# A change to a kernel

A Trainium2 kernel in Tile for eight cores. Each change is traced through the code before it is run; then its result is given, and at the end why.

## The inputs

From the reference program:

~~~python
D_MODEL = 2048
BATCH = 1
SEQ = 256
DEPTH = 1
MEM_LEN = 256
HEAD_DIM = 128
CONV_WIDTH = D_MODEL // 2
ATTN_WIDTH = D_MODEL - CONV_WIDTH
N_ATTN_HEADS = ATTN_WIDTH // HEAD_DIM
CONV_KERNEL = 31
MOBA_BLOCK = 256
MOBA_TOPK = 3
MOBA_Q_CHUNK = 16
N_XATTN_HEADS = 4
XATTN_HEAD_DIM = 128
XATTN_WIDTH = N_XATTN_HEADS * XATTN_HEAD_DIM
D_FF = 5632
ROPE_THETA = 10000.0
RMS_EPS = 1e-6
LN_EPS = 1e-5
FFN_RES_SCALE = 0.5
IN_PROJ_WIDTH = 2 * CONV_WIDTH + 3 * ATTN_WIDTH
NEG_INF = -1e30
kernel_name = 'hybrid_conformer_moba_macaron_layer'
_drawn_inputs = setup_float32
def setup_float32(seed: int = 0) -> dict:
    key = jax.random.key(0)
    ks = jax.random.split(key, 26)
    L = DEPTH
    def w(k, shape, fan_in):
        return jax.random.normal(k, shape, jnp.float32) * (fan_in ** -0.5)
    def gain(k, n):
        return 1.0 + 0.05 * jax.random.normal(k, (L, n), jnp.float32)
    def small(k, shape):
        return 0.02 * jax.random.normal(k, shape, jnp.float32)
    return {
        'x': jax.random.normal(ks[0], (BATCH, SEQ, D_MODEL), jnp.float32),
        'mem': jax.random.normal(ks[1], (BATCH, MEM_LEN, D_MODEL), jnp.float32),
        'ffn1_pre_g': gain(ks[2], D_MODEL),
        'ffn1_w_gu': w(ks[3], (L, D_MODEL, 2 * D_FF), D_MODEL),
        'ffn1_w_down': w(ks[4], (L, D_FF, D_MODEL), D_FF),
        'ffn1_post_g': gain(ks[5], D_MODEL),
        'mix_pre_g': gain(ks[6], D_MODEL),
        'w_in': w(ks[7], (L, D_MODEL, IN_PROJ_WIDTH), D_MODEL),
        'conv_w_dw': w(ks[8], (L, CONV_KERNEL, CONV_WIDTH), CONV_KERNEL),
        'conv_b_dw': small(ks[9], (L, CONV_WIDTH)),
        'conv_ln_g': gain(ks[10], CONV_WIDTH),
        'conv_ln_b': small(ks[11], (L, CONV_WIDTH)),
        'w_out': w(ks[12], (L, CONV_WIDTH + ATTN_WIDTH, D_MODEL), CONV_WIDTH + ATTN_WIDTH),
        'mix_post_g': gain(ks[13], D_MODEL),
        'xattn_pre_g': gain(ks[14], D_MODEL),
        'mem_g': gain(ks[15], D_MODEL),
        'xattn_w_q': w(ks[16], (L, D_MODEL, XATTN_WIDTH), D_MODEL),
        'xattn_w_kv': w(ks[17], (L, D_MODEL, 2 * XATTN_WIDTH), D_MODEL),
        'xattn_w_o': w(ks[18], (L, XATTN_WIDTH, D_MODEL), XATTN_WIDTH),
        'xattn_post_g': gain(ks[19], D_MODEL),
        'ffn2_pre_g': gain(ks[20], D_MODEL),
        'ffn2_w_gu': w(ks[21], (L, D_MODEL, 2 * D_FF), D_MODEL),
        'ffn2_w_down': w(ks[22], (L, D_FF, D_MODEL), D_FF),
        'ffn2_post_g': gain(ks[23], D_MODEL),
    }
def setup_float32(seed=0):
    import zlib
    import numpy as np
    out = dict(_drawn_inputs(seed))
    spreads = {}
    factors = {'conv_ln_b': 4.165, 'ffn2_pre_g': 2.994, 'ffn2_post_g': 4.301}
    for name, (base, spread) in spreads.items():
        noise = np.random.default_rng([zlib.crc32(name.encode()), seed]).standard_normal(out[name].shape)
        drawn = base * np.exp(spread * noise) if base else spread * noise
        out[name] = __import__('jax').numpy.asarray(drawn.astype(out[name].dtype))
    for name, factor in factors.items():
        out[name] = (out[name] * factor).astype(out[name].dtype)
    return out
def setup_inputs():
    return {k: jnp.asarray(v).astype(jnp.bfloat16) for k, v in setup_float32(0).items()}
~~~

## The kernel

This version passes the check below.

~~~python
import numpy as np
import concourse.bass as bass
from concourse import mybir
from concourse.masks import make_identity
ALL = ("core_a", "core_b", "hbm")
P = 128
NCH = 16
FF = 704
BF = mybir.dt.bfloat16
F32 = mybir.dt.float32
AF = mybir.ActivationFunctionType
OP = mybir.AluOpType
AX = mybir.AxisListType
GROUPS = [list(range(8))]
WINDOW = 3
def input_shard_spec():
    return {
        "ffn1_w_down": (None, ALL, None),
        "ffn2_w_down": (None, ALL, None),
        "conv_w_dw": (None, None, ALL),
        "conv_b_dw": (None, ALL),
        "conv_ln_g": (None, ALL),
        "conv_ln_b": (None, ALL),
        "xattn_w_kv": (None, None, ALL),
    }
def _rope_tables():
    inv = 1.0 / (10000.0 ** (np.arange(0, 128, 2, dtype=np.float32) / np.float32(128)))
    ang = np.arange(256, dtype=np.float32)[:, None] * inv[None, :].astype(np.float32)
    c, s = np.cos(ang).T.astype(np.float32), np.sin(ang).T.astype(np.float32)
    t = np.zeros((128, 2, 256), np.float32)
    t[:64, 0], t[64:, 0] = c, c
    t[:64, 1], t[64:, 1] = s, -s
    return t
def kernel(tc, ins, outs):
    nc = tc.nc
    out = outs[0]
    PE, ACT, DVE, POOL, SP = nc.tensor, nc.scalar, nc.vector, nc.gpsimd, nc.sync
    pid = SP.partition_id()
    rope_dram = nc.inline_tensor(_rope_tables(), "rope_tables")
    SYNC = mybir.DependencyInfo(mybir.DependencyClass.Sync, mybir.DependencyReason.DATA)
    import contextlib
    with contextlib.ExitStack() as es:
        pool = es.enter_context(tc.sbuf_pool(name="per", bufs=1))
        tmp = es.enter_context(tc.sbuf_pool(name="tmp", bufs=1))
        pp = es.enter_context(tc.psum_pool(name="pp", bufs=1))
        def T(shape, dt, name, **k):
            return pool.tile(shape, dt, name=name, **k)
        def PS(shape, dt=F32, tag="big"):
            return pp.tile(shape, dt, name="ps_" + tag, tag=tag, bufs={"big": 6, "sm": 2}[tag])
        ACT.preload_act_table_set("natural_log_exp_and_others")
        loads = []
        plan = []
        def S(t, fn):
            plan.append((t, len(plan), fn))
        def run_plan():
            for _, _, fn in sorted(plan, key=lambda e: e[:2]):
                fn()
            plan.clear()
        def L(dst, src):
            d = SP.dma_start(out=dst, in_=src)
            if len(loads) >= WINDOW:
                tc.add_manual_dep(d.ins, loads[-WINDOW].ins.name, SYNC, reason="pace")
            loads.append(d)
        g1a = T([16, P], BF, "g1a")
        ACT.dma_start(out=g1a[:], in_=ins["ffn1_pre_g"][0].rearrange("(c p) -> c p", p=P))
        xin = [T([P, 2048], BF, f"xin{h}") for h in range(2)]
        for q in range(2):
            for h in range(2):
                L(xin[h][:, q * 1024:(q + 1) * 1024], ins["x"][0, h * P:(h + 1) * P, q * 1024:(q + 1) * 1024])
        def gu_tiles(n):
            w = ins[f"ffn{n}_w_gu"][0].rearrange("k (two n) -> k two n", two=2)
            ts = []
            for c in range(NCH):
                t = T([P, 2, FF], BF, f"wgu_{n}_{c}", tag=f"wgu{c}")
                L(t[:], w[c * P:(c + 1) * P, :, bass.ds(pid * FF, FF)])
                ts.append(t)
            return ts
        def dn_tiles(n):
            w = ins[f"ffn{n}_w_down"][0]
            ts = [None] * 6
            for k in (4, 5, 0, 1, 2, 3):
                t = wd5 if k == 5 else T([P, 2048], BF, f"wd_{n}_{k}", tag=f"wd{k}")
                if k < 5:
                    for q in range(2):
                        L(t[:, q * 1024:(q + 1) * 1024], w[k * P:(k + 1) * P, q * 1024:(q + 1) * 1024])
                elif n == 1:
                    POOL.memset(t[0:64, :], 0.0)
                    L(t[64:128, :], w[640:704, :])
                ts[k] = t
            return ts
        wd5 = T([P, 2048], BF, "wd5")
        hT = T([P, 6, 256], BF, "hT")
        DVE.memset(hT[0:64, 5, :], 0.0)
        wgu1 = gu_tiles(1)
        wd1 = dn_tiles(1)
        xo = T([32, 2048], BF, "xo", tag="U0")
        for h in range(2):
            L(xo[h * 16:(h + 1) * 16, :], ins["x"][0, bass.ds(pid * 16 + h * P, 16), :])
        rope = T([P, 2, 256], F32, "rope")
        L(rope[:], rope_dram[:, :, :])
        win_d = ins["w_in"][0].rearrange("k (s n) -> k s n", s=5)
        win = []
        for c in range(NCH):
            t = T([P, 5, P], BF, f"win{c}", tag=f"win{c}")
            L(t[:], win_d[c * P:(c + 1) * P, :, bass.ds(pid * P, P)])
            win.append(t)
        wo = T([P, 2, 2048], BF, "wo")
        for s in (1, 0):
            L(wo[:, s, :], ins["w_out"][0, bass.ds(pid * P + s * 1024, P), :])
        memin = [T([P, 2048], BF, f"memin{h}", tag=f"xin{h}") for h in range(2)]
        for h in range(2):
            for q in range(2):
                L(memin[h][:, q * 1024:(q + 1) * 1024], ins["mem"][0, h * P:(h + 1) * P, q * 1024:(q + 1) * 1024])
        wkv = T([P, NCH, P], BF, "wkv", tag="wkv")
        wkv_d = ins["xattn_w_kv"][0].rearrange("(c p) n -> p c n", p=P)
        for q in range(4):
            L(wkv[:, q * 4:(q + 1) * 4, :], wkv_d[:, q * 4:(q + 1) * 4, :])
        wxo = [T([P, 2048], BF, f"wxo{q}", tag=("xin0", "xin1", "wqa", "wkv")[q]) for q in range(4)]
        wxo_d = ins["xattn_w_o"][0].rearrange("(c p) n -> p c n", p=P)
        wqt = [T([P, 512], BF, f"wq{c}", tag=f"win{c}") for c in range(NCH)]
        wq_d = ins["xattn_w_q"][0].rearrange("(c p) n -> p c n", p=P)
        L(wxo[2][:], wxo_d[:, 2, :])
        for c in range(NCH):
            L(wqt[c][:], wq_d[:, c, :])
        for q in (0, 1, 3):
            L(wxo[q][:], wxo_d[:, q, :])
        wgu2 = gu_tiles(2)
        wd2 = dn_tiles(2)
        ident = T([P, P], BF, "ident")
        make_identity(nc, ident[:])
        g1 = T([P, P], BF, "g1")
        g2 = T([64, P], BF, "g2")
        vecs = ["ffn1_pre_g", "ffn1_post_g", "mix_pre_g", "mix_post_g", "xattn_pre_g", "xattn_post_g", "ffn2_pre_g", "ffn2_post_g"]
        for i, v in enumerate(vecs):
            POOL.dma_start(out=g1[i * 16:(i + 1) * 16, :], in_=ins[v][0].rearrange("(c p) -> c p", p=P))
        DVE.memset(g2[:], 0.0)
        POOL.dma_start(out=g2[0:16, :], in_=ins["mem_g"][0].rearrange("(c p) -> c p", p=P))
        POOL.dma_start(out=g2[16:47, :], in_=ins["conv_w_dw"][0])
        POOL.dma_start(out=g2[47:48, :], in_=ins["conv_b_dw"][:, :])
        POOL.dma_start(out=g2[48:49, :], in_=ins["conv_ln_g"][:, :])
        POOL.dma_start(out=g2[49:50, :], in_=ins["conv_ln_b"][:, :])
        ones_d = T([P, P], BF, "ones_d")
        DVE.memset(ones_d[:], 1.0 / 2048)
        ones_f = T([P, P], F32, "ones_f")
        DVE.memset(ones_f[:], 1.0)
        ones_8 = T([8, P], F32, "ones_8")
        DVE.memset(ones_8[:], 1.0 / 1024)
        eps_r = T([P, 1], F32, "eps_r")
        DVE.memset(eps_r[:], 1e-6)
        mask = T([P, P], BF, "mask")
        DVE.memset(mask[:], 0.0)
        POOL.affine_select(out=mask[:], in_=mask[:], pattern=[[-1, P]], compare_op=OP.is_ge, fill=-1e30, base=0, channel_multiplier=1)
        gX = T([P, NCH], F32, "gX")
        pst = PS([P, 16], BF, "sm")
        PE.transpose(pst[:], g1a[:], ident[0:16, 0:16])
        DVE.tensor_copy(gX[:], pst[:])
        def bc_tok(g, n=16):
            return g.unsqueeze(2).broadcast_to([P, NCH, n])
        def bc_chunk(r):
            return r.unsqueeze(1).broadcast_to([P, NCH, 16])
        def rows_T(rows, g, dst, q, tag="sm"):
            pt = PS([P, 4, 256], BF, tag)
            for j in range(4):
                c = q * 4 + j
                for h in range(2):
                    PE.transpose(pt[:, j, h * P:(h + 1) * P], rows[h][:, c * P:(c + 1) * P], ident[:])
            for j in range(4):
                c = q * 4 + j
                if j % 2:
                    ACT.activation(dst[:, c, :], pt[:, j, :], AF.Copy, scale=g[:, c:c + 1])
                else:
                    DVE.tensor_scalar(dst[:, c, :], pt[:, j, :], g[:, c:c + 1], None, op0=OP.mult)
        def rows_rms(rows, rB, h, t):
            def squares():
                ss = tmp.tile([P, 2], F32, name="ss", bufs=2)
                for q in range(2):
                    s = slice(q * 1024, (q + 1) * 1024)
                    junk = tmp.tile([P, 1024], BF, name="junk", tag="gl_s", bufs=2)
                    if q == 0:
                        ACT.activation(junk[:], rows[h][:, s], AF.Square, accum_out=ss[:, 0:1])
                    else:
                        DVE.scalar_tensor_tensor(junk[:], rows[h][:, s], 1.0, rows[h][:, s], op0=OP.mult, op1=OP.mult, accum_out=ss[:, 1:2])
                st = tmp.tile([P, 1], F32, name="sst", bufs=2)
                DVE.tensor_tensor(st[:], ss[:, 0:1], ss[:, 1:2], op=OP.add)
                rs = tmp.tile([P, 1], F32, name="rs1", bufs=2)
                ACT.activation(rs[:], st[:], AF.Ln, bias=eps_r[:], scale=1.0 / 2048)
                ACT.activation(rs[:], rs[:], AF.Exp, scale=-0.5)
                dg = tmp.tile([P, P], F32, name="dgr", bufs=2)
                DVE.tensor_scalar(dg[:], ident[:], rs[:], None, op0=OP.mult)
                S_[h] = dg
            def spread():
                pr = PS([P, P], F32, "sm")
                PE.matmul(pr[:], lhsT=ones_f[:], rhs=S_[h][:], start=True, stop=True)
                DVE.tensor_copy(rB[:, h * P:(h + 1) * P], pr[:])
            S_ = [None, None]
            S(t, squares)
            S(t + 3, spread)
        def sigmoid(e, g):
            ACT.activation(e, g, AF.Exp, scale=-1.0)
            ACT.activation(e, e, AF.Ln, bias=1.0)
            ACT.activation(e, e, AF.Exp, scale=-1.0)
        class GateUp:
            def __init__(self, w, rhs, rB, h):
                self.w, self.rhs, self.rB, self.h = w, rhs, rB, h
                self.banks = [PS([P, 2, 2, P]) for _ in range(3)]
                self.started = set()
            def mm(self, j, c):
                r = self.banks[j // 2][:, j % 2]
                w = self.w
                if j < 5:
                    for u in range(2):
                        st = j // 2 not in self.started
                        self.started.add(j // 2)
                        PE.matmul(r[:, u, :], lhsT=w[c][:, u, j * P:(j + 1) * P], rhs=self.rhs(c), start=st, stop=(c == NCH - 1), skip_group_check=True)
                else:
                    assert 2 in self.started
                    for u in range(2):
                        PE.matmul(r[u * 64:(u + 1) * 64, 0, :], lhsT=w[c][:, u, 640:704], rhs=self.rhs(c), start=False, stop=(c == NCH - 1), skip_group_check=True, tile_position=(0, u * 64))
            def k_major(self, c):
                for j in (4, 0, 1, 2, 3):
                    self.mm(j, c)
            def m_major(self, c0, ts):
                for t, b in zip(ts, (2, 0, 1)):
                    def step(b=b):
                        for j in (2 * b, 2 * b + 1):
                            for c in range(0 if j == 5 else c0, NCH):
                                self.mm(j, c)
                        self.evac(b)
                    S(t, step)
            def evac(self, b):
                r = self.banks[b]
                gs = tmp.tile([P, 2, 2, P], F32, name="gl_s", tag="gl_s", bufs=2)
                gc = tmp.tile([P, 2, P], F32, name="gl_g", bufs=2)
                e = tmp.tile([P, 2, P], F32, name="gl_e", bufs=2)
                cols = slice(self.h * P, (self.h + 1) * P)
                hTb = hT[:, 2 * b:2 * b + 2, cols]
                rB = self.rB
                if b < 2:
                    DVE.tensor_tensor(gs[:].rearrange("p a b t -> p (a b) t"), r[:].rearrange("p a b t -> p (a b) t"), rB.unsqueeze(1).broadcast_to([P, 4, P]), op=OP.mult)
                    DVE.tensor_scalar(gc[:], gs[:, :, 0, :], -40.0, None, op0=OP.max)
                    sigmoid(e[:], gc[:])
                    flush()
                    DVE.tensor_tensor(gs[:, :, 1, :], gc[:], gs[:, :, 1, :], op=OP.mult)
                    fins.append(lambda: DVE.tensor_tensor(hTb, gs[:, :, 1, :], e[:], op=OP.mult))
                else:
                    DVE.tensor_tensor(gs[:, 0], r[:, 0], rB.unsqueeze(1).broadcast_to([P, 2, P]), op=OP.mult)
                    DVE.tensor_tensor(gs[:, 1, 0, :], r[:, 1, 0, :], rB, op=OP.mult)
                    DVE.tensor_scalar(gc[:, 0, :], gs[:, 0, 0, :], -40.0, None, op0=OP.max)
                    DVE.tensor_scalar(gc[64:128, 1, :], gs[0:64, 1, 0, :], -40.0, None, op0=OP.max)
                    sigmoid(e[:, 0, :], gc[:, 0, :])
                    sigmoid(e[64:128, 1, :], gc[64:128, 1, :])
                    flush()
                    DVE.tensor_tensor(gs[:, 0, 1, :], gc[:, 0, :], gs[:, 0, 1, :], op=OP.mult)
                    DVE.tensor_tensor(gs[64:128, 1, 1, :], gc[64:128, 1, :], gs[64:128, 1, 0, :], op=OP.mult)
                    def fin():
                        DVE.tensor_tensor(hTb[:, 0, :], gs[:, 0, 1, :], e[:, 0, :], op=OP.mult)
                        DVE.tensor_tensor(hTb[64:128, 1, :], gs[64:128, 1, 1, :], e[64:128, 1, :], op=OP.mult)
                    fins.append(fin)
        fins = []
        def flush():
            while fins:
                fins.pop(0)()
        Y = [None, None]
        def new_Y(h, nm):
            Y[h] = T([P, 8, NCH, 16], BF, f"Y{h}_{nm}", tag=f"Y{h}")
            return Y[h]
        evac_flip = [0]
        def evac_Y(y, m0, ps, on=None):
            o = y[:, :, m0:m0 + 4, :].rearrange("p s m t -> p m s t")
            i = ps[:].rearrange("p (m s t) -> p m s t", m=4, s=8)
            evac_flip[0] ^= 1
            if on is None and evac_flip[0]:
                DVE.tensor_copy(o, i)
            else:
                ACT.copy(o, i)
        def down(w, hT, h, y, t, tag="big", on=None, order=(4, 5, 0, 1, 2, 3)):
            def group(q, ks):
                for j in range(4):
                    m = q * 4 + j
                    for k in ks:
                        PE.matmul(pd[q][:, j * P:(j + 1) * P], lhsT=w[k][:, m * P:(m + 1) * P], rhs=hT[:, k, h * P:(h + 1) * P],
                                  start=(j == 0 and k == order[0]), stop=(k == order[-1]), skip_group_check=True)
            pd = [None] * 4
            def early(q):
                pd[q] = PS([P, 512], F32, tag)
                group(q, order[:4])
            def late(q):
                group(q, order[4:])
                evac_Y(y(), q * 4, pd[q], on)
            def whole(q):
                pd[q] = PS([P, 512], F32, tag)
                group(q, order)
                evac_Y(y(), q * 4, pd[q], on)
            S(t, lambda: early(0))
            S(t + 1.0, lambda: early(1))
            S(t + 2.1, lambda: late(0))
            S(t + 2.6, lambda: late(1))
            S(t + 3.2, lambda: whole(2))
            S(t + 4.8, lambda: whole(3))
        def reduce_scatter(h, y, nm):
            R = T([P, NCH, 16], BF, f"R{h}_{nm}", tag=f"R{h}")
            with tc.collective(replica_groups=GROUPS, shared_outs=[R[:].rearrange("p c t -> p (c t)")], shared_ins=[y[:].rearrange("p s c t -> p s (c t)")], sems=1, stream=f"s{h}") as cc:
                src, dst = y[:].rearrange("p s c t -> p s (c t)"), R[:].rearrange("p c t -> p (c t)")
                inc = cc.remote_dma_broadcast_einops(dst, src, remote_sem=cc.sems[0], reduce="R p S n -> S p n", op=OP.add)
                cc.wait_inc(cc.sems[0], inc, acquire=[dst], acquire_for_writing=[src])
            return R
        def all_gather(h, u, nm, rv=None):
            U = T([P, 8, NCH, 16], BF, f"U{h}_{nm}", tag=f"U{h}")
            dst, src = U[:].rearrange("p r c t -> p r (c t)"), u[:].rearrange("p c t -> p (c t)")
            if rv is None:
                with tc.collective(replica_groups=GROUPS, shared_outs=[dst], sems=1, stream=f"s{h}") as cc:
                    inc = cc.remote_dma_broadcast_einops(dst, src, remote_sem=cc.sems[0], repeat="R p n -> S p R n")
                    cc.wait_inc(cc.sems[0], inc, acquire=[dst])
                return U
            rB = T([P, 8, 16], F32, f"rB{h}_{nm}", tag=f"rB{h}")
            with tc.collective(replica_groups=GROUPS, shared_outs=[dst, rB[:]], sems=2, stream=f"s{h}") as cc:
                inc = cc.remote_dma_broadcast_einops(dst, src, remote_sem=cc.sems[0], repeat="R p n -> S p R n")
                inc2 = cc.remote_dma_broadcast_einops(rB[:], rv[:], remote_sem=cc.sems[1], repeat="R p n -> S p R n")
                cc.wait_inc(cc.sems[0], inc, acquire=[dst])
                cc.wait_inc(cc.sems[1], inc2, acquire=[rB[:]])
            return U, rB[:].rearrange("p r t -> p (r t)")
        class Stats:
            def __init__(self, h):
                self.h = h
            def squares(self, v):
                self.sq = tmp.tile([P, NCH, 16], BF, name=f"st_sq{self.h}")
                ACT.activation(self.sq[:], v, AF.Square)
            def sums(self):
                self.ps = PS([P, 16], F32, "sm")
                for c in range(NCH):
                    PE.matmul(self.ps[:], lhsT=ones_d[:], rhs=self.sq[:, c, :], start=(c == 0), stop=(c == NCH - 1))
            def rsqrt(self):
                self.sums()
                r = tmp.tile([P, 16], F32, name=f"st_r{self.h}", bufs=2)
                ACT.activation(r[:], self.ps[:], AF.Ln, bias=eps_r[:])
                ACT.activation(r[:], r[:], AF.Exp, scale=-0.5)
                self.r = r
        def post_norm(y, gname, hprev, nm, h, t, done, pre=None):
            st = Stats(h)
            def first():
                st.squares(y())
                st.t1 = tmp.tile([P, NCH, 16], F32, name=f"pn_t1{h}", tag=f"wa{h}")
                DVE.tensor_tensor(st.t1[:], y(), bc_tok(GV[gname]), op=OP.mult)
            def last():
                hn = T([P, NCH, 16], F32, f"hres{h}_{nm}", tag=f"hres{h}_{'ab'[ord(nm) % 2]}")
                t2 = tmp.tile([P, NCH, 16], F32, name=f"pn_t2{h}", tag=f"wb{h}")
                DVE.tensor_tensor(t2[:], st.t1[:], bc_chunk(st.r[:]), op=OP.mult)
                DVE.tensor_tensor(hn[:], t2[:], hprev(), op=OP.add)
                u = None
                if pre is not None:
                    u = tmp.tile([P, NCH, 16], BF, name=f"pr_u{h}")
                    DVE.tensor_tensor(u[:], hn[:], bc_tok(GV[pre]), op=OP.mult)
                done(hn, u)
            S(t, first)
            S(t + 0.5, st.rsqrt)
            S(t + 1.2, last)
        def pre_scale(v, h, t, done):
            st = Stats(h)
            S(t, lambda: st.squares(v()))
            S(t + 0.5, st.rsqrt)
            S(t + 0.9, lambda: done(st.r))
        xT = T([P, NCH, 256], BF, "xT", tag="xT")
        rBx = T([P, 256], F32, "rBx", tag="rB_rows")
        for q in range(4):
            S(1 + q, lambda q=q: rows_T(xin, gX, xT, q, "big" if q < 2 else "sm"))
        for h in range(2):
            rows_rms(xin, rBx, h, 9.0 + h)
        gA = GateUp(wgu1, lambda c: xT[:, c, 0:P], rBx[:, 0:P], 0)
        gB = GateUp(wgu1, lambda c: xT[:, c, P:256], rBx[:, P:256], 1)
        tk = 7.3
        def K(g, c):
            nonlocal tk
            S(tk, lambda: g.k_major(c))
            tk += 0.66
        nb = 0
        for c in range(12):
            K(gA, c)
            if c % 3 != 2:
                K(gB, nb)
                nb += 1
        for c in range(nb, 11):
            K(gB, c)
        gA.m_major(12, (23.6, 25.5, 26.6))
        gB.m_major(11, (27.7, 29.7, 37.5))
        S(30.5, flush)
        S(38.3, flush)
        gT = T([P, 8, NCH], F32, "gT")
        g2T = T([P, 64], F32, "g2T")
        GV = {v: gT[:, i, :] for i, v in enumerate(vecs)}
        GV["mem_g"] = g2T[:, 0:16]
        conv_b, ln_g, ln_b = g2T[:, 47:48], g2T[:, 48:49], g2T[:, 49:50]
        diag = T([P, 31, P], BF, "diag")
        def gains():
            pst = PS([P, P], BF, "sm")
            PE.transpose(pst[:], g1[:], ident[:])
            DVE.tensor_copy(gT[:].rearrange("p a b -> p (a b)"), pst[:])
            for i in (1, 7):
                DVE.tensor_scalar(gT[:, i, :], gT[:, i, :], 0.5, None, op0=OP.mult)
            pst = PS([P, 64], BF, "sm")
            PE.transpose(pst[:], g2[:], ident[0:64, 0:64])
            DVE.tensor_copy(g2T[:], pst[:])
        S(14, gains)
        def diags():
            for k in range(31):
                DVE.tensor_scalar(diag[:, k, :], ident[:], g2T[:, 16 + k:17 + k], None, op0=OP.mult)
        S(14.5, diags)
        h0 = [T([P, NCH, 16], F32, f"h0_{h}", tag=f"hres{h}_a") for h in range(2)]
        def own_rows():
            pt = PS([P, NCH, 32], BF, "sm")
            for c in range(NCH):
                PE.transpose(pt[:, c, :], xo[:, c * P:(c + 1) * P], ident[0:32, 0:32])
            for h in range(2):
                DVE.tensor_copy(h0[h][:], pt[:, :, h * 16:(h + 1) * 16])
        S(38.0, own_rows)
        h1, h2, h3 = [None, None], [None, None], [None, None]
        U1, U2 = [None, None], [None, None]
        Rs = [None, None]
        uu, rr_ = [None, None], [None, None]
        def ffn_down(w, hT, h, t, tag, nm):
            S(t - 0.01, lambda: new_Y(h, nm))
            down(w, hT, h, lambda: Y[h], t, tag, "act" if tag == "sm" else None)
            def rs():
                Rs[h] = reduce_scatter(h, Y[h], nm)
            S(t + 6.6, rs)
        def into_mixer(h, t):
            def done(hn, u):
                h1[h], uu[h] = hn, u
            post_norm(lambda: Rs[h][:], "ffn1_post_g", lambda: h0[h][:], "1", h, t, done, "mix_pre_g")
            def ag(r):
                U1[h] = all_gather(h, uu[h], "m", r)
            pre_scale(lambda: h1[h][:], h, t + 2.0, ag)
        ffn_down(wd1, hT, 0, 31.0, "sm", "f1")
        ffn_down(wd1, hT, 1, 38.8, "big", "f1")
        S(47.0, lambda: L(wd5[64:128, :], ins["ffn2_w_down"][0, 640:704, :]))
        into_mixer(0, 41.2)
        into_mixer(1, 49.0)
        ybuf = T([P, 30 + 256], BF, "ybuf")
        DVE.memset(ybuf[:, 0:30], 0.0)
        kT = T([P, 256], BF, "kT")
        qT = T([P, 256], BF, "qT")
        Vn = T([P, 2, P], BF, "Vn")
        scale = float(P) ** -0.5
        mixT = [T([P, 2, P], BF, f"mixT{h}") for h in range(2)]
        def mixer(h, t):
            t0 = h * P
            c_ = {}
            def ht(shape, dt, name, tag=None):
                c_[name] = tmp.tile(shape, dt, name=f"{name}{h}", tag=f"{tag or name}{h}")
                return c_[name]
            def win_conv(c0):
                if c0 == 0:
                    c_["psG"] = PS([P, 2, P])
                for c in range(c0, c0 + 8):
                    for s in (1, 0):
                        PE.matmul(c_["psG"][:, s, :], lhsT=win[c][:, s, :], rhs=U1[h][0][:, :, c, :], start=(c == 0 and s == 1), stop=(c == NCH - 1), skip_group_check=True)
            def win_qkv(c0):
                if c0 == 0:
                    c_["psA"] = PS([P, 3, P])
                for c in range(c0, c0 + 8):
                    for s in (0, 1, 2):
                        PE.matmul(c_["psA"][:, s, :], lhsT=win[c][:, 2 + s, :], rhs=U1[h][0][:, :, c, :], start=(c == 0 and s == 0), stop=(c == NCH - 1), skip_group_check=True)
            def conv_glu():
                rB = U1[h][1]
                gs = ht([P, 2, P], F32, "cv_s", "wa")
                DVE.tensor_tensor(gs[:], c_["psG"][:], rB.unsqueeze(1).broadcast_to([P, 2, P]), op=OP.mult)
                gc = ht([P, P], F32, "cv_g")
                DVE.tensor_scalar(gc[:], gs[:, 1, :], -40.0, None, op0=OP.max)
                sigmoid(gc[:], gc[:])
                rr = ht([P, 2, P], F32, "rr", "wb")
                DVE.tensor_tensor(rr[:], rope[:, :, t0:t0 + P], rB.unsqueeze(1).broadcast_to([P, 2, P]), op=OP.mult)
                DVE.tensor_tensor(ybuf[:, 30 + t0:30 + t0 + P], gc[:], gs[:, 0, :], op=OP.mult)
            def conv():
                c_["pc"] = PS([P, P])
                for k in range(31):
                    PE.matmul(c_["pc"][:], lhsT=diag[:, k, :], rhs=ybuf[:, t0 + k:t0 + k + P], start=(k == 0), stop=(k == 30))
            def roping():
                psA, rr = c_["psA"], c_["rr"]
                m1 = ht([P, 2, P], F32, "rp1", "wc")
                DVE.tensor_tensor(m1[:], psA[:, 0:2, :], rr[:, 0:1, :].broadcast_to([P, 2, P]), op=OP.mult)
                m2 = ht([P, 2, P], F32, "rp2")
                for a, b in ((0, 64), (64, 0)):
                    DVE.tensor_tensor(m2[a:a + 64], psA[b:b + 64, 0:2, :], rr[b:b + 64, 1:2, :].broadcast_to([64, 2, P]), op=OP.mult)
                DVE.tensor_tensor(qT[:, t0:t0 + P], m1[:, 0, :], m2[:, 0, :], op=OP.add)
                DVE.tensor_tensor(kT[:, t0:t0 + P], m1[:, 1, :], m2[:, 1, :], op=OP.add)
                DVE.tensor_tensor(ht([P, P], BF, "vT")[:], psA[:, 2, :], U1[h][1], op=OP.mult)
            def conv_out():
                yc = ht([P, 2, P], F32, "yc")
                ACT.activation(yc[:, 1, :], c_["pc"][:], AF.Square, bias=conv_b)
                DVE.tensor_scalar(yc[:, 0, :], c_["pc"][:], conv_b, None, op0=OP.add)
            nk = (h + 1) * P
            def scores():
                c_["pS"] = PS([P, nk])
                PE.matmul(c_["pS"][:], lhsT=qT[:, t0:t0 + P], rhs=kT[:, 0:nk], start=True, stop=False, skip_group_check=True)
                PE.matmul(c_["pS"][:, t0:t0 + P], lhsT=ident[:], rhs=mask[:], start=False, stop=True, skip_group_check=True)
                c_["pv"] = PS([P, P], BF, "sm")
                PE.transpose(c_["pv"][:], c_["vT"][:], ident[:])
                ACT.copy(Vn[:, h, :], c_["pv"][:])
            def conv_stats():
                c_["pstat"] = PS([1, 256], F32)
                PE.matmul(c_["pstat"][:], lhsT=ones_f[:, 0:1], rhs=c_["yc"][:].rearrange("p a b -> p (a b)"), start=True, stop=True)
            def softmax():
                pS = c_["pS"]
                mx = ht([P, 1], F32, "mx")
                DVE.reduce_max(mx[:], pS[:], axis=AX.X)
                nb = ht([P, 1], F32, "nb")
                DVE.tensor_scalar(nb[:], mx[:], -scale, None, op0=OP.mult)
                stl = T([1, 256], F32, f"stl{h}")
                DVE.tensor_copy(stl[:], c_["pstat"][:])
                c_["ST"] = ST = T([8, 256], F32, f"ST{h}")
                with tc.collective(replica_groups=GROUPS, shared_outs=[ST[:]], sems=1, stream=f"s{h}") as cc:
                    inc = cc.remote_dma_broadcast_einops(ST[:], stl[:], remote_sem=cc.sems[0], repeat="R p n -> S (R p) n")
                    cc.wait_inc(cc.sems[0], inc, acquire=[ST[:]])
                pr = ht([P, nk], F32, "prb", "wb")
                sm = ht([P, 1], F32, "sm_")
                ACT.activation(pr[:], pS[:], AF.Exp, bias=nb[:], scale=scale, accum_out=sm[:])
                rc = ht([P, 1], F32, "rc")
                DVE.reciprocal(rc[:], sm[:])
                DVE.tensor_scalar(ht([P, nk], BF, "pnb")[:], pr[:], rc[:], None, op0=OP.mult)
            def probs_T():
                c_["pT"] = pT = PS([P, 2, P], BF, "sm")
                for b in range(h + 1):
                    PE.transpose(pT[:, b, :], c_["pnb"][:, b * P:(b + 1) * P], ident[:])
                DVE.tensor_copy(ht([P, 2, P], BF, "pTs")[:, 0:h + 1, :], pT[:, 0:h + 1, :])
            def values():
                pO = PS([P, P])
                for b in range(h + 1):
                    PE.matmul(pO[:], lhsT=Vn[:, b, :], rhs=c_["pTs"][:, b, :], start=(b == 0), stop=(b == h))
                ACT.copy(mixT[h][:, 1, :], pO[:])
            def norm():
                pM = PS([P, 2, P], F32, "sm")
                PE.matmul(pM[:].rearrange("p a b -> p (a b)"), lhsT=ones_8[:], rhs=c_["ST"][:], start=True, stop=True)
                mu2 = ht([P, P], F32, "mu2")
                ACT.activation(mu2[:], pM[:, 0, :], AF.Square)
                xc = ht([P, P], F32, "lnxc", "wc")
                DVE.tensor_tensor(xc[:], c_["yc"][:, 0, :], pM[:, 0, :], op=OP.subtract)
                var = ht([P, P], F32, "lnvar")
                DVE.scalar_tensor_tensor(var[:], mu2[:], -1.0, pM[:, 1, :], op0=OP.mult, op1=OP.add)
                DVE.tensor_scalar(var[:], var[:], 0.0, 1e-5, op0=OP.max, op1=OP.add)
                ACT.activation(var[:], var[:], AF.Ln)
                ACT.activation(var[:], var[:], AF.Exp, scale=-0.5)
                DVE.tensor_scalar(xc[:], xc[:], ln_g, None, op0=OP.mult)
                DVE.tensor_tensor(xc[:], xc[:], var[:], op=OP.mult)
                DVE.tensor_scalar(xc[:], xc[:], ln_b, -40.0, op0=OP.add, op1=OP.max)
                sigmoid(var[:], xc[:])
                DVE.tensor_tensor(mixT[h][:, 0, :], xc[:], var[:], op=OP.mult)
            pw = [None] * 4
            def wout(q, ss):
                if 1 in ss:
                    pw[q] = PS([P, 512])
                for s in ss:
                    for j in range(4):
                        m = q * 4 + j
                        PE.matmul(pw[q][:, j * P:(j + 1) * P], lhsT=wo[:, s, m * P:(m + 1) * P], rhs=mixT[h][:, s, :], start=(j == 0 and s == 1), stop=(s == 0), skip_group_check=True)
                if 0 in ss:
                    evac_Y(Y[h], q * 4, pw[q])
            def rs():
                Rs[h] = reduce_scatter(h, Y[h], "m")
            S(t, lambda: win_conv(0))
            S(t + 1.0, lambda: win_conv(8))
            S(t + 2.1, lambda: win_qkv(0))
            S(t + 2.2, conv_glu)
            S(t + 3.7, lambda: win_qkv(8))
            S(t + 5.3, conv)
            S(t + 5.4, roping)
            S(t + 7.45, scores)
            S(t + 7.5, conv_out)
            S(t + 8.0, conv_stats)
            S(t + 8.1, softmax)
            S(t + 9.3, probs_T)
            S(t + 9.9, values)
            S(t + 10.3, lambda: new_Y(h, "m"))
            for q in range(2):
                S(t + 10.4 + q * 0.2, lambda q=q: wout(q, (1,)))
            S(t + 11.0, norm)
            for q in range(2):
                S(t + 13.6 + q * 0.2, lambda q=q: wout(q, (0,)))
            for q in range(2, 4):
                S(t + 13.8 + q * 0.2, lambda q=q: wout(q, (1, 0)))
            S(t + 15.5, rs)
        memT = T([P, NCH, 256], BF, "memT", tag="xT")
        KV = T([P, 8, 256], BF, "KV")
        Vx = T([P, 2, 4, P], BF, "Vx")
        rBm = T([P, 256], F32, "rBm", tag="rB_rows")
        def memory(t):
            for q in range(4):
                S(t + q, lambda q=q: rows_T(memin, GV["mem_g"], memT, q))
            for h in range(2):
                rows_rms(memin, rBm, h, t + 3.5 + 0.5 * h)
            def kv():
                psk = PS([P, 256], F32)
                for c in range(NCH):
                    PE.matmul(psk[:], lhsT=wkv[:, c, :], rhs=memT[:, c, :], start=(c == 0), stop=(c == NCH - 1))
                kvo = T([P, 256], BF, "kvo")
                DVE.tensor_tensor(kvo[:], psk[:], rBm[:], op=OP.mult)
                with tc.collective(replica_groups=GROUPS, shared_outs=[KV[:]], sems=1, stream="k") as cc:
                    inc = cc.remote_dma_broadcast_einops(KV[:], kvo[:], remote_sem=cc.sems[0], repeat="R p n -> S p R n")
                    cc.wait_inc(cc.sems[0], inc, acquire=[KV[:]])
            def vt():
                for mb in range(2):
                    pv = PS([P, 4, P], BF, "sm")
                    for a in range(4):
                        PE.transpose(pv[:, a, :], KV[:, 4 + a, mb * P:(mb + 1) * P], ident[:])
                    DVE.tensor_copy(Vx[:, mb], pv[:])
            S(t + 7.4, kv)
            S(t + 11.0, vt)
        def xattn(h, t):
            c_ = {}
            def ht(shape, dt, name, tag=None):
                c_[name] = tmp.tile(shape, dt, name=f"{name}{h}", tag=f"{tag or name}{h}")
                return c_[name]
            def done(hn, u):
                h2[h], uu[h] = hn, u
            def setr(r):
                rr_[h] = r
            post_norm(lambda: Rs[h][:], "mix_post_g", lambda: h1[h][:], "2", h, t, done, "xattn_pre_g")
            pre_scale(lambda: h2[h][:], h, t + 1.9, setr)
            def queries(as_):
                if 0 in as_:
                    c_["pq"] = PS([P, 4, 16])
                for a in as_:
                    for c in range(NCH):
                        PE.matmul(c_["pq"][:, a, :], lhsT=wqt[c][:, a * P:(a + 1) * P], rhs=uu[h][:, c, :], start=(a == 0 and c == 0), stop=(c == NCH - 1), skip_group_check=True)
            def scores():
                q = ht([P, 4, 32], BF, "xq")
                DVE.memset(q[:], 0.0)
                DVE.tensor_tensor(q[:, :, 0:16], c_["pq"][:], rr_[h][:].unsqueeze(1).broadcast_to([P, 4, 16]), op=OP.mult)
                c_["pS"] = pS = PS([P, 256])
                for a in range(4):
                    PE.matmul(pS[a * 32:(a + 1) * 32, :], lhsT=q[:, a, :], rhs=KV[:, a, :], start=True, stop=True, tile_position=(0, a * 32), skip_group_check=True)
            def softmax():
                pS = c_["pS"]
                mx = ht([P, 1], F32, "xmx")
                DVE.reduce_max(mx[:], pS[:], axis=AX.X)
                nb = ht([P, 1], F32, "xnb")
                DVE.tensor_scalar(nb[:], mx[:], -scale, None, op0=OP.mult)
                pr = ht([P, 256], F32, "xpr", "wa")
                sm = ht([P, 1], F32, "xsm")
                ACT.activation(pr[:], pS[:], AF.Exp, bias=nb[:], scale=scale, accum_out=sm[:])
                rc = ht([P, 1], F32, "xrc")
                DVE.reciprocal(rc[:], sm[:])
                DVE.tensor_scalar(ht([P, 256], BF, "xpn")[:], pr[:], rc[:], None, op0=OP.mult)
            def probs_T():
                pT = PS([P, 2, P], BF, "sm")
                for b in range(2):
                    PE.transpose(pT[:, b, :], c_["xpn"][:, b * P:(b + 1) * P], ident[:])
                DVE.tensor_copy(ht([P, 2, P], BF, "xpTs")[:], pT[:])
            def values():
                pO = PS([P, 4, 16], F32, "sm")
                first = True
                for a in range(4):
                    for b in range(2):
                        PE.matmul(pO[:, a, :], lhsT=Vx[:, b, a, :], rhs=c_["xpTs"][:, b, a * 32:a * 32 + 16], start=first, stop=(b == 1), skip_group_check=True)
                        first = False
                DVE.tensor_copy(ht([P, 4, 16], BF, "xo_")[:], pO[:])
            def project():
                c_["py"] = py = PS([P, NCH, 16], F32)
                first = True
                for m in range(NCH):
                    for a in range(4):
                        PE.matmul(py[:, m, :], lhsT=wxo[a][:, m * P:(m + 1) * P], rhs=c_["xo_"][:, a, :], start=first, stop=(a == 3), skip_group_check=True)
                        first = False
            def done3(hn, u):
                h3[h], uu[h] = hn, u
            def ag(r):
                U2[h] = all_gather(h, uu[h], "f2", r)
            S(t + 2.0, lambda: queries((0, 1)))
            S(t + 2.7, lambda: queries((2, 3)))
            S(t + 4.2, scores)
            S(t + 5.0, softmax)
            S(t + 6.4, probs_T)
            S(t + 7.0, values)
            S(t + 7.5, project)
            post_norm(lambda: c_["py"][:], "xattn_post_g", lambda: h2[h][:], "3", h, t + 9.3, done3, "ffn2_pre_g")
            pre_scale(lambda: h3[h][:], h, t + 11.3, ag)
        mixer(0, 46.0)
        mixer(1, 54.0)
        memory(57.0)
        xattn(0, 65.5)
        xattn(1, 74.5)
        def ffn2_up(h, t):
            c_ = {}
            def start():
                U, rB = U2[h]
                g = c_["g"] = GateUp(wgu2, lambda c: U[:, :, c, :], rB, h)
                tail.mm, tail.evac = g.mm, g.evac
            tail = GateUp.__new__(GateUp)
            S(t - 0.01, start)
            for c in range(8):
                S(t + c * 0.66, lambda c=c: c_["g"].k_major(c))
            tail.m_major(8, (t + 5.3, t + 7.8, t + 10.0))
            S(t + 12.5, flush)
        def finish(h, t):
            c_ = {}
            def done(hn, u):
                c_["ub"] = ub = tmp.tile([P, NCH, 16], BF, name=f"pr_u{h}")
                DVE.tensor_copy(ub[:], hn[:])
            post_norm(lambda: Rs[h][:], "ffn2_post_g", lambda: h3[h][:], "4", h, t, done)
            def ag():
                c_["U"] = all_gather(h, c_["ub"], "fin")
            def back():
                c_["Uc"] = Uc = T([P, NCH, 8, 16], BF, f"Uc{h}", tag=f"Y{h}")
                DVE.tensor_copy(Uc[:], c_["U"][:].rearrange("p r c t -> p c r t"))
                of = T([P, 2048], BF, f"of{h}", tag=f"xin{h}")
                for q in range(4):
                    pt = PS([P, 4, P], BF, "sm")
                    for j in range(4):
                        PE.transpose(pt[:, j, :], Uc[:, q * 4 + j].rearrange("p r t -> p (r t)"), ident[:])
                    if q % 2:
                        ACT.copy(of[:, q * 512:(q + 1) * 512], pt[:].rearrange("p a b -> p (a b)"))
                    else:
                        DVE.tensor_copy(of[:, q * 512:(q + 1) * 512], pt[:].rearrange("p a b -> p (a b)"))
                SP.dma_start(out=out[0, h * P:(h + 1) * P, :], in_=of[:])
            S(t + 2.2, ag)
            S(t + 5.0, back)
        ffn2_up(0, 83.0)
        ffn_down(wd2, hT, 0, 97.0, "big", "f2")
        ffn2_up(1, 103.5)
        ffn_down(wd2, hT, 1, 117.0, "big", "f2")
        finish(0, 108.0)
        finish(1, 128.0)
        with tc.manual_schedule(engines={mybir.EngineType.PE, mybir.EngineType.Activation, mybir.EngineType.DVE}):
            run_plan()
~~~

## The check

Each version is built for the chip and then run in the instruction-level simulator with its race detector on. The run must end, and the outputs must be finite and agree with the reference within bounds. A version can fail by a data race, a semaphore race, a deadlock, NaN or inf, wrong values, a read of memory that it has not written, or a refusal by the build. The simulator fills memory that was never written with NaN and refuses most reads of bytes that still belong to an earlier tile. Tile gives a tile its slot at its first write; tiles of one tag take their slots in the order in which the code first writes them, while other ready work may be reordered; a deadlock over slots is found when the kernel is built.

## Change 1, to the kernel above

~~~diff
--- before.py
+++ after.py
@@ -63,7 +63,8 @@
             loads.append(d)
         g1a = T([16, P], BF, "g1a")
         ACT.dma_start(out=g1a[:], in_=ins["ffn1_pre_g"][0].rearrange("(c p) -> c p", p=P))
-        xin = [T([P, 2048], BF, f"xin{h}") for h in range(2)]
+        xin2 = T([P, 2, 2048], BF, "xin2", tag="xin")
+        xin = [xin2[:, h, :] for h in range(2)]
         for q in range(2):
             for h in range(2):
                 L(xin[h][:, q * 1024:(q + 1) * 1024], ins["x"][0, h * P:(h + 1) * P, q * 1024:(q + 1) * 1024])
@@ -91,6 +92,8 @@
         wd5 = T([P, 2048], BF, "wd5")
         hT = T([P, 6, 256], BF, "hT")
         DVE.memset(hT[0:64, 5, :], 0.0)
+        mo = T([32, 2048], BF, "mo", tag="U1")
+        L(mo[:], ins["mem"][0, bass.ds(pid * 32, 32), :])
         wgu1 = gu_tiles(1)
         wd1 = dn_tiles(1)
         xo = T([32, 2048], BF, "xo", tag="U0")
@@ -99,31 +102,29 @@
         rope = T([P, 2, 256], F32, "rope")
         L(rope[:], rope_dram[:, :, :])
         win_d = ins["w_in"][0].rearrange("k (s n) -> k s n", s=5)
-        win = []
+        win4 = [T([P, 4, 5, P], BF, f"win{g}", tag=f"win{g}") for g in range(4)]
         for c in range(NCH):
-            t = T([P, 5, P], BF, f"win{c}", tag=f"win{c}")
-            L(t[:], win_d[c * P:(c + 1) * P, :, bass.ds(pid * P, P)])
-            win.append(t)
+            L(win4[c // 4][:, c % 4], win_d[c * P:(c + 1) * P, :, bass.ds(pid * P, P)])
+        win = [win4[c // 4][:, c % 4] for c in range(NCH)]
         wo = T([P, 2, 2048], BF, "wo")
         for s in (1, 0):
             L(wo[:, s, :], ins["w_out"][0, bass.ds(pid * P + s * 1024, P), :])
-        memin = [T([P, 2048], BF, f"memin{h}", tag=f"xin{h}") for h in range(2)]
-        for h in range(2):
-            for q in range(2):
-                L(memin[h][:, q * 1024:(q + 1) * 1024], ins["mem"][0, h * P:(h + 1) * P, q * 1024:(q + 1) * 1024])
         wkv = T([P, NCH, P], BF, "wkv", tag="wkv")
         wkv_d = ins["xattn_w_kv"][0].rearrange("(c p) n -> p c n", p=P)
         for q in range(4):
             L(wkv[:, q * 4:(q + 1) * 4, :], wkv_d[:, q * 4:(q + 1) * 4, :])
-        wxo = [T([P, 2048], BF, f"wxo{q}", tag=("xin0", "xin1", "wqa", "wkv")[q]) for q in range(4)]
         wxo_d = ins["xattn_w_o"][0].rearrange("(c p) n -> p c n", p=P)
-        wqt = [T([P, 512], BF, f"wq{c}", tag=f"win{c}") for c in range(NCH)]
+        wxoA = T([P, 2, 2048], BF, "wxoA", tag="xT")
+        wxoB = [T([P, 2048], BF, f"wxo{q}", tag=("wqa", "wkv")[q - 2]) for q in (2, 3)]
+        wxo = [wxoA[:, 0, :], wxoA[:, 1, :], wxoB[0], wxoB[1]]
+        wq4 = [T([P, 4, 512], BF, f"wq{g}", tag=f"win{g}") for g in range(4)]
+        wqt = [wq4[c // 4][:, c % 4, :] for c in range(NCH)]
         wq_d = ins["xattn_w_q"][0].rearrange("(c p) n -> p c n", p=P)
-        L(wxo[2][:], wxo_d[:, 2, :])
-        for c in range(NCH):
-            L(wqt[c][:], wq_d[:, c, :])
-        for q in (0, 1, 3):
-            L(wxo[q][:], wxo_d[:, q, :])
+        for q in (2, 0, 1):
+            L(wxo[q][:, :], wxo_d[:, q, :])
+        for g in range(4):
+            L(wq4[g][:], wq_d[:, g * 4:(g + 1) * 4, :])
+        L(wxo[3][:, :], wxo_d[:, 3, :])
         wgu2 = gu_tiles(2)
         wd2 = dn_tiles(2)
         ident = T([P, P], BF, "ident")
@@ -411,7 +412,7 @@
                 PE.transpose(pt[:, c, :], xo[:, c * P:(c + 1) * P], ident[0:32, 0:32])
             for h in range(2):
                 DVE.tensor_copy(h0[h][:], pt[:, :, h * 16:(h + 1) * 16])
-        S(38.0, own_rows)
+        S(38.7, own_rows)
         h1, h2, h3 = [None, None], [None, None], [None, None]
         U1, U2 = [None, None], [None, None]
         Rs = [None, None]
@@ -432,8 +433,8 @@
         ffn_down(wd1, hT, 0, 31.0, "sm", "f1")
         ffn_down(wd1, hT, 1, 38.8, "big", "f1")
         S(47.0, lambda: L(wd5[64:128, :], ins["ffn2_w_down"][0, 640:704, :]))
-        into_mixer(0, 41.2)
-        into_mixer(1, 49.0)
+        into_mixer(0, 45.0)
+        into_mixer(1, 53.0)
         ybuf = T([P, 30 + 256], BF, "ybuf")
         DVE.memset(ybuf[:, 0:30], 0.0)
         kT = T([P, 256], BF, "kT")
@@ -577,21 +578,39 @@
             for q in range(2, 4):
                 S(t + 13.8 + q * 0.2, lambda q=q: wout(q, (1, 0)))
             S(t + 15.5, rs)
-        memT = T([P, NCH, 256], BF, "memT", tag="xT")
+        MT = T([P, 8, NCH, 32], BF, "MT", tag="xin")
         KV = T([P, 8, 256], BF, "KV")
         Vx = T([P, 2, 4, P], BF, "Vx")
-        rBm = T([P, 256], F32, "rBm", tag="rB_rows")
-        def memory(t):
-            for q in range(4):
-                S(t + q, lambda q=q: rows_T(memin, GV["mem_g"], memT, q))
-            for h in range(2):
-                rows_rms(memin, rBm, h, t + 3.5 + 0.5 * h)
+        mT = T([P, NCH, 32], BF, "mT")
+        def memory(t, tkv, tvt):
+            c_ = {}
+            def squares():
+                c_["ss"] = ss = tmp.tile([32, 1], F32, name="mss")
+                junk = tmp.tile([P, 1024], BF, name="junk", tag="gl_s", bufs=2)
+                c_["sb"] = sb = tmp.tile([32, 1], F32, name="msb")
+                ACT.activation(junk[0:32, :], mo[:, 0:1024], AF.Square, accum_out=ss[:])
+                junk = tmp.tile([P, 1024], BF, name="junk", tag="gl_s", bufs=2)
+                DVE.scalar_tensor_tensor(junk[0:32, :], mo[:, 1024:2048], 1.0, mo[:, 1024:2048], op0=OP.mult, op1=OP.mult, accum_out=sb[:])
+                DVE.tensor_tensor(ss[:], ss[:], sb[:], op=OP.add)
+                ACT.activation(ss[:], ss[:], AF.Ln, bias=eps_r[0:32, :], scale=1.0 / 2048)
+                ACT.activation(ss[:], ss[:], AF.Exp, scale=-0.5)
+                DVE.tensor_scalar(mo[:, 0:1024], mo[:, 0:1024], ss[:], None, op0=OP.mult)
+                ACT.activation(mo[:, 1024:2048], mo[:, 1024:2048], AF.Copy, scale=ss[:])
+            def turn():
+                pt = PS([P, NCH, 32], BF, "sm")
+                for c in range(NCH):
+                    PE.transpose(pt[:, c, :], mo[:, c * P:(c + 1) * P], ident[0:32, 0:32])
+                DVE.tensor_tensor(mT[:], pt[:], GV["mem_g"].unsqueeze(2).broadcast_to([P, NCH, 32]), op=OP.mult)
+                dst, src = MT[:].rearrange("p r c t -> p r (c t)"), mT[:].rearrange("p c t -> p (c t)")
+                with tc.collective(replica_groups=GROUPS, shared_outs=[dst], sems=1, stream="k") as cc:
+                    inc = cc.remote_dma_broadcast_einops(dst, src, remote_sem=cc.sems[0], repeat="R p n -> S p R n")
+                    cc.wait_inc(cc.sems[0], inc, acquire=[dst])
             def kv():
                 psk = PS([P, 256], F32)
                 for c in range(NCH):
-                    PE.matmul(psk[:], lhsT=wkv[:, c, :], rhs=memT[:, c, :], start=(c == 0), stop=(c == NCH - 1))
+                    PE.matmul(psk[:], lhsT=wkv[:, c, :], rhs=MT[:, :, c, :], start=(c == 0), stop=(c == NCH - 1))
                 kvo = T([P, 256], BF, "kvo")
-                DVE.tensor_tensor(kvo[:], psk[:], rBm[:], op=OP.mult)
+                DVE.tensor_copy(kvo[:], psk[:])
                 with tc.collective(replica_groups=GROUPS, shared_outs=[KV[:]], sems=1, stream="k") as cc:
                     inc = cc.remote_dma_broadcast_einops(KV[:], kvo[:], remote_sem=cc.sems[0], repeat="R p n -> S p R n")
                     cc.wait_inc(cc.sems[0], inc, acquire=[KV[:]])
@@ -601,8 +620,10 @@
                     for a in range(4):
                         PE.transpose(pv[:, a, :], KV[:, 4 + a, mb * P:(mb + 1) * P], ident[:])
                     DVE.tensor_copy(Vx[:, mb], pv[:])
-            S(t + 7.4, kv)
-            S(t + 11.0, vt)
+            S(t, squares)
+            S(t + 5.0, turn)
+            S(tkv, kv)
+            S(tvt, vt)
         def xattn(h, t):
             c_ = {}
             def ht(shape, dt, name, tag=None):
@@ -672,11 +693,11 @@
             S(t + 7.5, project)
             post_norm(lambda: c_["py"][:], "xattn_post_g", lambda: h2[h][:], "3", h, t + 9.3, done3, "ffn2_pre_g")
             pre_scale(lambda: h3[h][:], h, t + 11.3, ag)
-        mixer(0, 46.0)
-        mixer(1, 54.0)
-        memory(57.0)
-        xattn(0, 65.5)
-        xattn(1, 74.5)
+        mixer(0, 50.0)
+        mixer(1, 58.0)
+        memory(12.0, 64.0, 69.0)
+        xattn(0, 71.2)
+        xattn(1, 79.3)
         def ffn2_up(h, t):
             c_ = {}
             def start():
@@ -689,6 +710,7 @@
                 S(t + c * 0.66, lambda c=c: c_["g"].k_major(c))
             tail.m_major(8, (t + 5.3, t + 7.8, t + 10.0))
             S(t + 12.5, flush)
+        of2 = T([P, 2, 2048], BF, "of2", tag="xin")
         def finish(h, t):
             c_ = {}
             def done(hn, u):
@@ -700,7 +722,7 @@
             def back():
                 c_["Uc"] = Uc = T([P, NCH, 8, 16], BF, f"Uc{h}", tag=f"Y{h}")
                 DVE.tensor_copy(Uc[:], c_["U"][:].rearrange("p r c t -> p c r t"))
-                of = T([P, 2048], BF, f"of{h}", tag=f"xin{h}")
+                of = of2[:, h, :]
                 for q in range(4):
                     pt = PS([P, 4, P], BF, "sm")
                     for j in range(4):
@@ -709,14 +731,14 @@
                         ACT.copy(of[:, q * 512:(q + 1) * 512], pt[:].rearrange("p a b -> p (a b)"))
                     else:
                         DVE.tensor_copy(of[:, q * 512:(q + 1) * 512], pt[:].rearrange("p a b -> p (a b)"))
-                SP.dma_start(out=out[0, h * P:(h + 1) * P, :], in_=of[:])
+                SP.dma_start(out=out[0, h * P:(h + 1) * P, :], in_=of)
             S(t + 2.2, ag)
             S(t + 5.0, back)
-        ffn2_up(0, 83.0)
-        ffn_down(wd2, hT, 0, 97.0, "big", "f2")
-        ffn2_up(1, 103.5)
-        ffn_down(wd2, hT, 1, 117.0, "big", "f2")
-        finish(0, 108.0)
-        finish(1, 128.0)
+        ffn2_up(0, 85.8)
+        ffn_down(wd2, hT, 0, 99.0, "big", "f2")
+        ffn2_up(1, 105.0)
+        ffn_down(wd2, hT, 1, 118.0, "big", "f2")
+        finish(0, 111.0)
+        finish(1, 130.0)
         with tc.manual_schedule(engines={mybir.EngineType.PE, mybir.EngineType.Activation, mybir.EngineType.DVE}):
             run_plan()
~~~

### Trace

1. Hunks, in diff order.
- `xin2` [P,2,2048] BF, tag `xin`, replaces two tiles with tags `xin0`/`xin1`; `xin` becomes two views.
- `mo` [32,2048] BF, tag `U1`, one load of 32 `mem` rows per core.
- `win4`: four tiles with tags `win0..win3` replace sixteen; `win` is a list of views. The `memin` loads go.
- `wxoA` [P,2,2048] BF moves to tag `xT`; `wxoB` keeps tags `wqa`/`wkv`; `wq4` takes tags `win0..3`. Load order becomes wxo 2, 0, 1, then wq, then wxo 3.
- `own_rows` moves to 38.7, `into_mixer` to 45/53.
- `memT` and `rBm` go; `MT` (tag `xin`) and `mT` appear; `memory` becomes squares, turn, kv, vt, with one more collective on stream "k".
- Mixer, xattn, ffn2 and finish times shift; `of2` (tag `xin`) replaces the two `of` tiles; the output DMA takes the view `of`.

2. `xin` views: `xin2[:, h, :]` is [P,2048]. The loads `xin[h][:, q*1024:(q+1)*1024]` cover q=0,1 and h=0,1, so all 8192 bytes per partition are written. `rows_T` and `rows_rms` slice the views the same way. Tag `xin` order in code: `xin2` by the early `L`, then `MT` by the collective in `turn`, then `of2` in `back`. `xin2`'s last readers are the plan's `rows_T` (1 to 4) and `squares` (9, 10), all before `turn` at 17. `MT`'s reader is `kv` at 64, before `back` at 116. That tag's order follows its use.

3. `mo`, tag `U1`. Its `L` comes before any `U1` gather in the code; its readers are `squares` at 12 and `turn` at 17. The first gather into `U1_m` is at 53.0+2.0+0.9 = 55.9. The size is 4096 bytes, equal to 8*16*16*2. Row check: core p loads rows 32p..32p+31, so `MT[:, r, c, t]` is token 32r+t, and `MT[:, :, c, :]` flattens to 256 columns in token order. The values agree.

4. `squares` operands: `mo[:, 0:1024]` on 32 partitions from partition 0; `junk[0:32, :]` is 2048 bytes in `gl_s`; `ss` and `sb` are both written by accumulators, then added. Scale 1/2048 with eps 1e-6 gives the RMS factor, and both halves are scaled in place, DVE on one and ACT on the other. All SBUF inputs start in quadrant 0. `eps_r` is written by a memset traced before the plan.

5. `turn`: sixteen bf16 transposes of [32,128] fill `pt` [P,16,32], 1024 bytes, inside one bank. The Trainium skill's PSUM page says 1- or 2-byte transposes write in paired 2-byte slots; each run is 32 long, even and aligned, so each element lands at its own address. The multiply has one PSUM input and `GV["mem_g"]`, a view of `g2T`, which `gains` writes at 14; `turn` runs at 17. That closes on `S(14, gains)`.

6. `win4` and `wq4`: slot size is max(4*640, 4*512) elements, 5120 bytes; four give 20480, as sixteen of 1280 did. `win[c]` is [P,5,P], so `win[c][:, 2 + s, :]` holds. `wq4[0]` must wait for the last read of `win4[0]`, `win_qkv(0)` in mixer 1, at 60.1; queries come at 73.2. Every `win4` load precedes the `wq4` loads in code. No cycle there by itself.

7. Tag `xT` now holds two tiles: `wxoA` and `xT` [P,NCH,256], 8192 bytes each, with `bufs=1`. Which is written first in code order? `wxoA` is written by
`for q in (2, 0, 1):` / `L(wxo[q][:, :], wxo_d[:, q, :])`,
which executes at once: `L` calls `SP.dma_start` immediately, and only `S` defers. At q=2 it writes `wxoB[0]` (tag `wqa`); at q=0 it writes `wxoA[:, 0, :]`, the first write of `wxoA`; at q=1 the second half.
`xT` is written only by `rows_T`, through `S(1 + q, lambda q=q: rows_T(xin, gX, xT, q, ...))`. That lambda runs inside `run_plan()`, the last line of the kernel. So the code's order of first writes on tag `xT` is `wxoA`, then `xT`.

8. Could the scheduler still put `xT` first, since its work is ready early? Tiles of one tag are first written in the code's order, so `wxoA` takes the only slot and `xT` waits for its release. Where does `wxoA` come free? Its readers are `lhsT=wxo[a][:, m * P:(m + 1) * P]` in `project`, for a=0 and 1. `project` is planned at 71.2+7.5 = 78.7 for h=0 and 79.3+7.5 = 86.8 for h=1. The release depends on the latter.

9. Follow the ring. The first evacuation of `rows_T`, at plan time 1, does `DVE.tensor_scalar(dst[:, c, :], ...)` with c=0 into `xT`; it needs the slot, hence project(1) on PE. DVE and ACT are under `manual_schedule`, so their streams keep plan order, and this evacuation precedes almost everything else on DVE. project(1) reads `c_["xo_"]`, copied by DVE from `pO` in `values` at 86.3, long behind the blocked instruction. Also by data alone: xT feeds `gA.k_major`, then `hT`, `down`, the reduce-scatter, `h1`, mixer, `h2`, queries, softmax, `xo_`, project. So project(1) needs `xT` and `xT` needs project(1). The ring exists for every timing.

10. Was the same shape harmless before? The earlier partner of `xT` was `memT`, first written by `rows_T(memin, ...)` in the plan at 57 and later, after `xT`. `wxo0`/`wxo1` shared `xin0`/`xin1`, whose first writes were the very early `L` of `x`. In both, the first-used tile was also the first written in code. The new placement of `wxoA` inverts that.

11. Remaining places. `wxo[3]` on tag `wkv` waits for `kv` at 64, later than the wq loads; consistent. `wd5` is reloaded for `ffn2` inside the plan, unchanged. `of2` halves are disjoint, and `in_=of` is already a view. Space: `mT` adds 1024 bytes and `mss`/`msb` are tiny, while `xin`, `win` and `U1` keep their totals, so growth is small. The two "k" collectives are chained by data, `MT` then `kvo`. No other fault appears.

12. Weighing: the ring on tag `xT` is certain on every schedule, since code order fixes who gets the single slot, and slot deadlocks are found while building. Nothing else found competes with it. The forecast is that the build reports a deadlock with `xT` waiting for the slot that `wxoA` holds.

Verdict before the run: it deadlocks (chance of passing: 5 in 100).

### Result

The version deadlocked.

~~~text
concourse.bass_interp.DeadlockException: Deadlock detected!
Tile MT_320 (needed by I-628, InstRemoteDMABroadcastHostgenTriggerAnt from kernel.py::605) is waiting for a slot of tag 'xin' of pool 'per' (bufs=1); all of that tag's slots are held by xin2_108.
Tile xT_300 (needed by I-336, InstTensorScalarPtr from kernel.py::173) is waiting for a slot of tag 'xT' (without tag= or offset=, a tile's tag is its name) of pool 'per' (bufs=1); all of that tag's slots are held by wxoA_200.
Tile wq0_203 (needed by I-210, InstDMACopy from kernel.py::60) is waiting for a slot of tag 'win0' of pool 'per' (bufs=1); all of that tag's slots are held by win0_172.
Tile wq1_204 (needed by I-211, InstDMACopy from kernel.py::60) is waiting for a slot of tag 'win1' of pool 'per' (bufs=1); all of that tag's slots are held by win1_173.
Tile wq2_205 (needed by I-212, InstDMACopy from kernel.py::60) is waiting for a slot of tag 'win2' of pool 'per' (bufs=1); all of that tag's slots are held by win2_174.
If the tiles on a line above must be live at the same time, raise bufs= for their tag or give some of them another tag.
Core 0, ins I-213, InstDMACopy from kernel.py::60 deadlocked waiting for instruction I-210, InstDMACopy from kernel.py::60 to complete in instruction I-213
Core 0, ins I-214, InstDMACopy from kernel.py::60 deadlocked waiting for instruction I-211, InstDMACopy from kernel.py::60 to complete in instruction I-214
Core 0, ins I-224, InstDMACopy from kernel.py::60 deadlocked waiting for instruction I-218, InstDMACopy from kernels/tile_own_d9
~~~

## Trying a fix

Steps 7 to 9 found this fault: `xT_300`, needed by I-336 at line 173, waits for the slot held by `wxoA_200`. `MT_320` and `wq0_203` to `wq2_205` wait behind it. The repair tried here traces the first write of `wxoA` after that of `xT`. The message is cut.

~~~diff
--- before.py
+++ after.py
@@ -121,6 +121,5 @@
         wqt = [wq4[c // 4][:, c % 4, :] for c in range(NCH)]
         wq_d = ins["xattn_w_q"][0].rearrange("(c p) n -> p c n", p=P)
-        for q in (2, 0, 1):
-            L(wxo[q][:, :], wxo_d[:, q, :])
+        L(wxo[2][:, :], wxo_d[:, 2, :])
         for g in range(4):
             L(wq4[g][:], wq_d[:, g * 4:(g + 1) * 4, :])
@@ -433,4 +432,5 @@
         ffn_down(wd1, hT, 0, 31.0, "sm", "f1")
         ffn_down(wd1, hT, 1, 38.8, "big", "f1")
+        S(38.6, lambda: SP.dma_start(out=wxoA[:], in_=wxo_d[:, 0:2, :]))
         S(47.0, lambda: L(wd5[64:128, :], ins["ffn2_w_down"][0, 640:704, :]))
         into_mixer(0, 45.0)
~~~

At 38.6 the load is traced after `rows_T` and after the last read of `xT` at 37.5, and before `project` at 78.7, so the slot passes forward. The load stands outside the pacing chain, so it waits for no `wq4` or `wgu2` load. Sizes stay equal and no tile is added. The remaining risk is a fault that the early deadlock hid, in the new `mem` gather or in the shifted plan times. Chance of passing: 82 in 100.

The patched version passed the check.

The run confirms that moving the two `wxoA` loads behind `rows_T` removes the deadlock and that no second fault stops the check. The patched version was not run on a chip. This cures the fault: the order of first writes itself changes. It gives up the place of those loads ahead of the `wq4` loads and their `WINDOW` pacing. Calling `L` inside the same `S` would keep the pacing, behind the `wd2` loads; no run tested it.

## Why change 1 failed

The deciding rule comes from the text of the check: tiles of one tag are first written in the order in which the code writes them. A deferred write counts where its closure runs, in `run_plan()`. Before the change, `xT` shared its tag with `memT`, whose first write came later in the same plan, so the single slot passed forward.

On a chip. The build stops while the instructions are being ordered, so no program exists and nothing reaches a chip.

The trace in hindsight. Step 7 decided it: `L` "executes at once" while `rows_T` is deferred. Step 9 followed the ring to `DVE.tensor_scalar`, which fits I-336, an InstTensorScalarPtr. The recount agrees: 79.3+7.5 = 86.8, 53.0+2.0+0.9 = 55.9, 4*640 elements = 5120 bytes.

The result bears out steps 2 and 6. The waits on `xin` and `win0` to `win2` are named in the message, but the patched version leaves both tags as they were and passes, so they only followed from the ring.

To carry over. When a tile moves to a single-slot tag shared with another, list the first write of each tile in the order the code executes, counting deferred closures at the point where they run. Check that no use of the tile written earlier depends on the tile written later, for example through data, through the fixed order of an engine's instructions, through a manual dependency such as the pacing, or through a wait for another tag's slot.
